# A change to a kernel

A Trainium2 kernel in raw Bass. Each change is traced through the code before it is run; then its result is given, and at the end why.

## The inputs

From the reference program:

~~~python
D_MODEL = 1024
BATCH = 1
SEQ = 512
DEPTH = 1
CHUNK = 64
N_META = 16
EPS = 1e-6
D_MIX = D_MODEL
M_HEADS = 4
M_HEAD_DIM = (D_MIX // 2) // M_HEADS
M_WIDTH = M_HEADS * M_HEAD_DIM
CONV_W = 4
F_HEADS = 8
F_HEAD_DIM = (D_MIX - M_WIDTH) // F_HEADS
F_WIDTH = F_HEADS * F_HEAD_DIM
Q_BLOCK = 128
PROJ_SIZES = (M_WIDTH, M_WIDTH, M_WIDTH, M_WIDTH, M_HEADS, M_HEADS, F_WIDTH, F_WIDTH, F_WIDTH, F_HEADS)
PROJ_DIM = 4 * M_WIDTH + 2 * M_HEADS + 3 * F_WIDTH + F_HEADS
PEER_HEADS = 8
N_KEYS = 128
N_EXPERTS = N_KEYS * N_KEYS
PEER_TOPK = 16
PEER_QDIM = 256
PEER_HALF = PEER_QDIM // 2
PEER_TOKEN_BLOCK = 128
D_FF = 2816
FOURIER_GROUPS = 8
FOURIER_GROUP_DIM = 64
D_FOURIER = FOURIER_GROUPS * FOURIER_GROUP_DIM
D_SCONV = 512
SCONV_WIDTH = 3
DN_HEADS = 4
DN_HEAD_DIM = 128
D_DN = DN_HEADS * DN_HEAD_DIM
DN_CONV_WIDTH = 3
N_BRANCH = 3
PROJ_SIZES_2 = (D_FOURIER, 3 * D_SCONV, 3 * D_DN, D_DN, 2 * DN_HEADS, 2 * DN_HEADS, N_BRANCH * D_MODEL)
def setup_inputs(seed=0):
    out = dict(first_inputs(seed))
    for name, value in second_inputs(seed + 1).items():
        if name != "x":
            out[name + "_2"] = value
    return out
def setup_inputs(seed=0):
    import zlib
    import numpy as np
    out = dict(_drawn_inputs(seed))
    spreads = {}
    factors = {'b_igate': 8.0,
     'm_out_norm': 4.64,
     'f_q_norm': 8.0,
     'f_k_norm': 8.0,
     'norm_ffn': 5.503,
     'dn_norm_2': 4.165}
    for name, (base, spread) in spreads.items():
        noise = np.random.default_rng([zlib.crc32(name.encode()), seed]).standard_normal(out[name].shape)
        drawn = base * np.exp(spread * noise) if base else spread * noise
        out[name] = __import__('jax').numpy.asarray(drawn.astype(out[name].dtype))
    for name, factor in factors.items():
        out[name] = (out[name] * factor).astype(out[name].dtype)
    return out
~~~

## The kernel

This version passes the check below. Parts that the changes do not touch are left out, as marked.

~~~python
from contextlib import ExitStack
import numpy as np
import concourse.bass as bass
from concourse import mybir
ALU = mybir.AluOpType
ACT = mybir.ActivationFunctionType
AX = mybir.AxisListType
F32 = mybir.dt.float32
F32R = mybir.dt.float32r
U32 = mybir.dt.uint32
P = 128
D = 1024
META = 16
T = 512
# ... lines 15 to 19 left out
TB = [(b * P, min(P, L - b * P)) for b in range((L + P - 1) // P)]
MH, FH, FD = 4, 8, 64
# ... lines 22 to 31 left out
WIDE = 512
# ... lines 33 to 85 left out
class Steps:
    def __init__(self, sem, names, looped=False):
        self.sem, self.names, self.looped = sem, list(names), looped
        self.index = {n: i for i, n in enumerate(self.names)}
        assert len(self.index) == len(self.names)
    def at(self, eng, name, turn=0):
        v = turn * len(self.names) + (self.index[name] + (1 if self.looped else 0))
        if not isinstance(v, int) or v > 0:
            eng.wait_ge(self.sem, v)
    def done(self, ins):
        ins.then_inc(self.sem, 1)
# ... lines 97 to 100 left out
    cols = w.shape[2]
# ... lines 102 to 111 left out
    cols = w.shape[2]
# ... lines 113 to 116 left out
class Splitter:
    def __init__(self, nc, e, name, parts=2, hi=None, lo=None):
        self.nc, self.e, self.base, self.parts = nc, e, e.base[name], parts
        self.cols = e.w[name].shape[2]
        self.h, self.l = hi, lo
    def hi(self, act, it, k, dst=None, free=None):
        e = self.e
        act.wait_ge(e.slot_full[k % SLOTS], it * 16 + 16 * ((self.base + k) // SLOTS + 1))
        act.wait_ge(e.tiles_used, it * SLOTS + (self.base + k + 5 - self.parts))
        self.nc.scalar.activation(self.h[:, k % self.parts, 0:self.cols], e.ring[:, k % SLOTS, 0:self.cols],
                                  ACT.Copy).then_inc(e.hi_done, 1)
    def lo(self, dve, it, k):
        e = self.e
        dve.wait_ge(e.hi_done, it * SLOTS + (self.base + k + 1))
# ... lines 131 to 133 left out
    def wait(self, pe, it, k):
        pe.wait_ge(self.e.lo_done, it * SLOTS + (self.base + k + 1))
# ... lines 136 to 154 left out
def phase_linear(nc, e, name, nxt, src, n, evac, parts):
# ... lines 156 to 159 left out
    def store(eng, it, k):
        eng.wait_ge(e.tiles_used, it * SLOTS + (wt.base + k + 5))
        evac[1](it, k, e.ps[:, 2 * k:2 * k + 2, 0:HL]).then_inc(taken, 1)
# ... lines 163 to 192 left out
def phase_norm(nc, e, tag, src, gain, dst, tail=None):
    by_act, by_dve, sum_done = e.sem(f"{tag}_by_act"), e.sem(f"{tag}_by_dve"), e.sem(f"{tag}_sum")
# ... lines 195 to 198 left out
    with nc.Block() as block:
        @block.scalar
        def _(act):
            for c in range(0, DC, 2):
                if c >= 4:
                    act.wait_ge(sum_done, c - 3)
                nc.scalar.activation(e.sq[:, c % 4], src[:, c], ACT.Square).then_inc(by_act, 1)
            act.wait_ge(sum_done, DC)
            nc.scalar.activation(halves(e.r0), e.ps[:, 0:2, 0:HL], ACT.Sqrt, bias=e.eps[:, 0:1],
                                 scale=1.0 / D).then_inc(by_act, 1)
            if tail is None:
                for c in range(DC):
                    act.wait_ge(by_dve, first + c + 1)
                    nc.scalar.activation(dst[0][:, c], tmp[:, c % 4], ACT.Copy).then_inc(by_act, 1)
        @block.tensor
        def _(pe):
            for c in range(DC):
                pe.wait_ge(by_dve if c % 2 else by_act, c // 2 + 1)
# ... lines 217 to 221 left out
        def _(dve):
            for c in range(1, DC, 2):
                if c >= 4:
                    dve.wait_ge(sum_done, c - 3)
                nc.vector.tensor_tensor(e.sq[:, c % 4], src[:, c], src[:, c], ALU.mult).then_inc(by_dve, 1)
            dve.wait_ge(by_act, first)
            nc.vector.reciprocal(e.r1, e.r0).then_inc(by_dve, 1)
            dve.wait_ge(by_dve, first)
            for c in range(DC):
                if tail is None and c >= 4:
                    dve.wait_ge(spent, c - 3)
                nc.vector.scalar_tensor_tensor(out=tmp[:, c % 4], in0=src[:, c], scalar=gain[:, c:c + 1], in1=e.r1,
                                               op0=ALU.mult, op1=ALU.mult).then_inc(by_dve, 1)
                if tail is not None:
                    dve.wait_ge(by_dve, first + c + 1)
# ... lines 237 to 239 left out
        def _(pool):
            if tail is None:
                for c in range(DC):
                    pool.wait_ge(by_act, first + c + 1)
                    nc.gpsimd.tensor_tensor(dst[1][:, c], tmp[:, c % 4], dst[0][:, c].bitcast(F32),
                                            ALU.subtract).then_inc(spent, 1)
def phase_split(nc, e, tag, src, dst):
    rounded = e.sem(f"{tag}_hi")
    with nc.Block() as block:
        @block.scalar
        def _(act):
            for i in range(len(src)):
                nc.scalar.activation(dst[0][:, i], src[i], ACT.Copy).then_inc(rounded, 1)
# ... lines 253 to 262 left out
def phase_head_norm(nc, e, tag, tiles, per, scale, gains, outs=None, mul=None):
# ... lines 264 to 267 left out
    rows = 16
    at = slice(SPREAD_AT, SPREAD_AT + rows)
    pick, spread = (e.c[f"{x}_pair" if per == 2 else f"{x}_all"] for x in ("pick", "spread"))
    with nc.Block() as block:
        @block.scalar
        def _(act):
# ... lines 274 to 278 left out
            nc.scalar.activation(halves(e.r0[at]), e.ps[at, 0:2, 0:HL], ACT.Sqrt, bias=e.eps[at, 0:1],
                                 scale=scale).then_inc(squares, 1)
# ... lines 281 to 298 left out
        def _(dve):
            dve.wait_ge(squares, n + 1)
            nc.vector.reciprocal(e.r1[at], e.r0[at]).then_inc(scaled, 1)
            for i in range(n):
                dve.wait_ge(sums, n + i + 1)
                r = e.ps[:, 2 + 2 * (i % 3):4 + 2 * (i % 3), 0:HL]
                for o, g in zip(outs[i] if outs else [tiles[i]], gains[i]):
                    ap = nc.vector.scalar_tensor_tensor(out=halves(o), in0=halves(tiles[i]), scalar=g, in1=r,
                                                        op0=ALU.mult, op1=ALU.mult)
                ap.then_inc(scaled, 1)
                if mul is not None and i % 2:
                    dve.wait_ge(scaled, i + 2)
                    nc.vector.tensor_tensor(tiles[i], tiles[i], mul[i], ALU.mult)
        @block.gpsimd
        def _(pool):
            for i in range(0, n if mul is not None else 0, 2):
                pool.wait_ge(scaled, i + 2)
                nc.gpsimd.tensor_tensor(tiles[i], tiles[i], mul[i], ALU.mult).then_inc(gated, 1)
def phase_conv_silu(nc, e, tag, tiles, taps):
    k = len(taps[0])
    st = [Steps(e.sem(f"{tag}{b}"), [f"tap{j}" for j in range(k)] + ["silu"]) for b in range(2)]
    with nc.Block() as block:
        @block.vector
        def _(dve):
            for i in range(len(tiles)):
                x, out, s = tiles[i], e.sq[:, i % 2], st[i % 2]
                for j, (d, w) in enumerate(taps[i]):
                    s.at(dve, f"tap{j}", i // 2)
                    if d == 0:
                        nc.vector.tensor_scalar(out, x, w, None, ALU.mult).then_inc(s.sem, 1)
                    else:
                        o = out[:, -d:L] if d < 0 else out[:, 0:L - d]
                        xi = x[:, 0:L + d] if d < 0 else x[:, d:L]
                        nc.vector.scalar_tensor_tensor(out=o, in0=xi, scalar=w, in1=o, op0=ALU.mult,
# ... lines 333 to 339 left out
def phase_values(nc, e, nxt, src, vt, parts):
    name = "w_v"
    out, taken = e.sem("v_out"), e.sem("v_taken")
    nb = len(TB)
    wt = Splitter(nc, e, name, 4, *parts)
    flat = src.flat
    with nc.Block() as block:
# ... lines 347 to 350 left out
        def _(pe):
            for it in range(2):
                wt.wait(pe, it, SLOTS - 1)
                for b, (t0, rows) in enumerate(TB):
# ... lines 355 to 365 left out
        def _(act):
            for k in range(SLOTS):
                wt.hi(act, 0, k)
            for it in range(2):
                for b, (t0, rows) in enumerate(TB):
                    if b < nb - 1:
                        act.wait_ge(out, it * (nb - 1) + b + 1)
                    else:
                        act.wait_ge(e.tiles_used, e.base[name] + SLOTS * (it + 1) + 4)
                    nc.scalar.activation(vt[0:rows, b, it * WIDE:(it + 1) * WIDE], e.ps[0:rows, b, :],
                                         ACT.Copy).then_inc(taken, 1)
# ... lines 377 to 391 left out
def phase_gates1(nc, e, src, g, raw, parts):
    st = Steps(e.sem("g1"), ["hi", "lo", "z", "bias", "abs", "exp", "ln", "min", "lf", "cum", "a", "runmax", "at", "evac"])
    with nc.Block() as block:
# ... lines 395 to 398 left out
        def _(pe):
# ... lines 400 to 408 left out
            for b, (t0, rows) in enumerate(TB):
# ... lines 410 to 415 left out
        def _(act):
            act.wait_ge(e.sems["wg1_in"], 16)
            nc.scalar.activation(parts[0], raw, ACT.Copy).then_inc(st.sem, 1)
            st.at(act, "bias")
            nc.scalar.activation(halves(g.raw), e.ps[0:16, 0:2, 0:HL], ACT.Identity,
                                 bias=e.p["bias1"][0:16]).then_inc(st.sem, 1)
            st.at(act, "abs")
            nc.scalar.activation(g.t1, g.raw, ACT.Abs).then_inc(st.sem, 1)
            st.at(act, "exp")
            nc.scalar.activation(g.t2, g.t1, ACT.Exp, scale=-1.0).then_inc(st.sem, 1)
            st.at(act, "ln")
            nc.scalar.activation(g.t1, g.t2, ACT.Ln, bias=e.one[0:16]).then_inc(st.sem, 1)
        @block.vector
        def _(dve):
# ... lines 430 to 436 left out
            nc.vector.tensor_tensor_scan(g.cum, e.ones_row[0:16], g.t2, 0.0, ALU.mult, ALU.add).then_inc(st.sem, 1)
# ... lines 438 to 443 left out
            st.at(dve, "evac")
            nc.vector.tensor_copy(g.acol[:, 0:4], e.ps[:, 4, 0:16].rearrange("p (b h) -> p b h", h=4))
            nc.vector.tensor_copy(g.acol[0:16, 4], e.ps[0:16, 4, 16:20]).then_inc(st.sem, 1)
def pieces(t0):
    return [(a, b) for a, b in ((t0, WIDE), (WIDE, L)) if a < b]
def counts(order):
    return {step: i + 1 for i, step in enumerate(order)}
def phase_mlstm(nc, e, g, q, k, vt, y):
    nb = len(TB)
    heads = range(MH)
    by_pe, by_act, by_dve = e.sem("ml_pe"), e.sem("ml_act"), e.sem("ml_dve")
    fills = [(h, x) for h in heads for x in ["nm"] + list(range(nb)) + ["guard"]]
    pe_order = []
    for u, (h, x) in enumerate(fills):
        pe_order.append(("fill", h, x))
        if x == "guard" and h == MH - 1:
            pe_order.append(("sum", h, nb - 1))
        elif x == "nm" and h:
            pe_order.append(("sum", h - 1, nb - 1))
        elif x in range(1, nb):
            pe_order.append(("sum", h, x - 1))
    act_order, dve_order = [("nm", 0)], [("diag", 0)]
    for h in heads:
        more = h + 1 < MH
        act_order += [("exp", h, sb) for sb in range(nb)] + [("guard", h)] + [("nm", h + 1)] * more + [("abs", h)]
        dve_order += ([("weigh", h, sb) for sb in range(nb)] + [("diag", h + 1)] * more +
                      [("max", h), ("recip", h), ("out", h)])
    pe_at, act_at, dve_at = counts(pe_order), counts(act_order), counts(dve_order)
    et, pt, nm = e.sq[:, 0:2], e.sq[:, 2:4], e.et
    num, den = 2048, 3072
    psf, c = e.psf, e.c
    slot = {f: 1024 * (u % 2) for u, f in enumerate(fills)}
    with nc.Block() as block:
        @block.tensor
        def _(pe):
            def fill(h, x):
                u, at = fills.index((h, x)), slot[h, x]
                if u >= 2:
                    h0, x0 = fills[u - 2]
                    if x0 in ("nm", "guard"):
                        pe.wait_ge(by_act, act_at[x0, h0])
                    else:
                        pe.wait_ge(by_dve, dve_at["weigh", h0, x0])
                if x == "nm":
                    for a, b in pieces(0):
                        mm = nc.tensor.matmul(psf[:, at + a:at + b], c["bc_nm"][0:4, h * P:(h + 1) * P],
                                              g.rmax[:, a:b])
                elif x == "guard":
                    for a, b in pieces(0):
                        nc.tensor.matmul(psf[:, at + a:at + b], c["bc_nm"][0:4, h * P:(h + 1) * P], g.rmax[:, a:b],
                                         start=True, stop=False)
                        mm = nc.tensor.matmul(psf[:, at + a:at + b], c["bc_nf"][0:16, h * P:(h + 1) * P],
                                              g.cum[:, a:b], start=False, stop=True)
                else:
                    t0, rows = TB[x]
                    for a, b in pieces(t0):
                        mm = nc.tensor.matmul(psf[0:rows, at + a:at + b], k[:, h, t0:t0 + rows], q[:, h, a:b])
                mm.then_inc(by_pe, 1)
            def add(h, sb):
                t0, rows = TB[sb]
                pe.wait_ge(by_dve, dve_at["weigh", h, sb])
                if sb == 0 and h:
                    pe.wait_ge(by_dve, dve_at["out", h - 1])
                last = sb == nb - 1
                for a, b in pieces(t0):
                    end = last if b == L else sb == nb - 2
                    nc.tensor.matmul(psf[:, num + a:num + b], vt[0:rows, sb, h * P:(h + 1) * P],
                                     pt[0:rows, sb % 2, a:b], start=(sb == 0), stop=end)
                    mm = nc.tensor.matmul(psf[:, den + a:den + b], c["ones"][0:rows], pt[0:rows, sb % 2, a:b],
                                          start=(sb == 0), stop=end)
                mm.then_inc(by_pe, 1)
            for what, h, x in pe_order:
                if what == "fill":
# ... lines 517 to 520 left out
        def _(act):
            def maxima(h):
                act.wait_ge(by_pe, pe_at["fill", h, "nm"])
                if h:
                    act.wait_ge(by_dve, dve_at["diag", h - 1])
                at = slot[h, "nm"]
                nc.scalar.activation(nm, psf[:, at:at + L], ACT.Copy).then_inc(by_act, 1)
            maxima(0)
            for h in heads:
                for sb, (t0, rows) in enumerate(TB):
                    act.wait_ge(by_dve, dve_at["weigh", h, sb - 2] if sb >= 2 else dve_at["diag", h])
                    if h and sb < 2:
                        act.wait_ge(by_dve, dve_at["weigh", h - 1, nb - 1])
                    ex = nc.scalar.activation(et[0:rows, sb % 2, t0:t0 + rows], e.dg[0:rows, t0:t0 + rows], ACT.Exp,
                                              bias=g.acol[0:rows, sb, h:h + 1])
                    if t0 + rows < L:
                        act.wait_ge(by_act, act_at["nm", h])
                        ex = nc.scalar.activation(et[0:rows, sb % 2, t0 + rows:L], nm[0:rows, t0 + rows:L],
                                                  ACT.Exp, bias=g.acol[0:rows, sb, h:h + 1])
                    ex.then_inc(by_act, 1)
                at = slot[h, "guard"]
                act.wait_ge(by_pe, pe_at["fill", h, "guard"])
                if h:
                    act.wait_ge(by_dve, dve_at["out", h - 1])
                nc.scalar.activation(e.r0, psf[:, at:at + L], ACT.Exp).then_inc(by_act, 1)
                if h + 1 < MH:
                    maxima(h + 1)
                act.wait_ge(by_pe, pe_at["sum", h, nb - 1])
                nc.scalar.activation(e.r1, psf[:, den:den + L], ACT.Abs).then_inc(by_act, 1)
        @block.vector
        def _(dve):
            def diagonal(h):
                dve.wait_ge(by_act, act_at["nm", h])
                for t0, rows in TB:
                    dg = nc.vector.tensor_tensor(e.dg[0:rows, t0:t0 + rows], nm[0:rows, t0:t0 + rows],
                                                 c["below"][0:rows, 0:rows], ALU.add)
                dg.then_inc(by_dve, 1)
            diagonal(0)
            for h in heads:
                for sb, (t0, rows) in enumerate(TB):
                    dve.wait_ge(by_act, act_at["exp", h, sb])
                    dve.wait_ge(by_pe, pe_at["fill", h, sb])
                    if sb >= 2 or h:
                        dve.wait_ge(by_pe, pe_at[("sum", h, sb - 2) if sb >= 2 else ("sum", h - 1, nb - 1)])
                    at = slot[h, sb]
                    nc.vector.scalar_tensor_tensor(out=pt[0:rows, sb % 2, t0:L], in0=psf[0:rows, at + t0:at + L],
                                                   scalar=float(P) ** -0.5, in1=et[0:rows, sb % 2, t0:L],
                                                   op0=ALU.mult, op1=ALU.mult).then_inc(by_dve, 1)
                if h + 1 < MH:
                    diagonal(h + 1)
                dve.wait_ge(by_act, act_at["abs", h])
                nc.vector.tensor_tensor(e.r0, e.r0, e.r1, ALU.max).then_inc(by_dve, 1)
                dve.wait_ge(by_dve, dve_at["max", h])
                nc.vector.reciprocal(e.r1, e.r0).then_inc(by_dve, 1)
# ... lines 575 to 593 stand in the diff
                    diag = z == t0 + rows
                    nc.tensor.matmul(o, qz[:, h, t0:t0 + rows], k[:, h // 2, a:z], start=True, stop=False)
                    mm = nc.tensor.matmul(o, c["bc_fox"][0:16, h * P:h * P + rows], g.cum[:, a:z], start=False,
                                          stop=not diag)
# ... lines 598 to 631 stand in the diff
                                             c["ident"][0:rows, 0:rows])
# ... lines 633 to 683 stand in the diff
        e.sem(x) for x in ("keys_in", "q_done", "scored", "ranked", "dropped"))
    wt = Splitter(nc, e, name, 2, *w)
    n, nb = 2 * PH, T // P
    loops = n // SLOTS
    with nc.Block() as block:
        @block.sync
        def _(sp):
            sp.dma_start(keys, e.w["keys"]).then_inc(keys_in, 16)
            stream(e, sp, name, nxt)
        @block.tensor
        def _(pe):
            pe.sem_inc(q_done, SLOTS)
            pe.sem_inc(dropped, SLOTS)
            pe.sem_inc(scored, SLOTS)
            def query(it, k):
                wt.wait(pe, it, k)
                pe.wait_ge(q_done, it * SLOTS + (k + 1))
                for c in range(DC):
                    for j, (part, lhsT) in enumerate(((0, wt.h), (1, wt.h), (0, wt.l))):
                        mm = nc.tensor.matmul(e.ps[:, k % SLOTS, :], lhsT[:, k % 2, c * P:(c + 1) * P],
                                              src[part][:, c, META:L], start=(c == 0 and j == 0),
                                              stop=(c == DC - 1 and j == 2))
                mm.then_inc(e.tiles_used, 1)
            def scores(it, k):
                pe.wait_ge(q_done, it * SLOTS + (k + 1 + SLOTS))
                pe.wait_ge(dropped, it * SLOTS + (k + 1))
                for b in range(nb):
                    mm = nc.tensor.matmul(e.ps[:, 4 + k, b * P:(b + 1) * P], q[:, k, b * P:(b + 1) * P],
                                          keys[:, it * SLOTS + k])
                mm.then_inc(scored, 1)
            def tile(it, k, more):
                if more:
                    query(it, k + 1)
                scores(it, k)
            query(0, 0)
            pe.wait_ge(keys_in, 16)
            run_tiles(pe, loops, tile)
        @block.scalar
        def _(act):
            wt.hi(act, 0, 0)
            def tile(it, k, more):
                if more:
                    wt.hi(act, it, k + 1)
                act.wait_ge(e.tiles_used, it * SLOTS + (wt.base + k + 5))
                act.wait_ge(scored, it * SLOTS + (k + 1))
                nc.scalar.activation(q[:, k], e.ps[:, k, :], ACT.Copy).then_inc(q_done, 1)
# ... lines 730 to 760 left out
def phase_topk(nc, e, val, idx, idxf, k):
    names = ["cand", "max1", "idx1", "drop", "max2", "idx2", "split", "cvt", "change", "choose", "ranks",
             "eq", "exp", "mul", "red", "recip", "gate", "turn", "tevac"]
    nb = T // P
    st = [Steps(e.sem(f"topk{b}"), names) for b in range(2)]
    psf, c = e.psf, e.c
    with nc.Block() as block:
        @block.tensor
        def _(pe):
            for n in range(nb):
                s, base = st[n % 2], (n % 2) * 2048
                s.at(pe, "turn", n // 2)
                for j, x in enumerate((k[n % 2].row, k[n % 2].col, k[n % 2].gate)):
                    mm = nc.tensor.transpose(psf[:, base + j * P:base + (j + 1) * P],
# ... lines 775 to 777 left out
        def _(act):
            def turned(n):
                s = st[n % 2]
                s.at(act, "tevac", n // 2)
                for j, x in enumerate((e.rowT, e.colT, e.gateT)):
                    base = (n % 2) * 2048 + j * P
                    cp = nc.scalar.activation(x[:, n * P:(n + 1) * P], psf[:, base:base + P], ACT.Copy)
                cp.then_inc(s.sem, 1)
            for n in range(nb):
                s, b = st[n % 2], k[n % 2]
                s.at(act, "exp", n // 2)
                nc.scalar.activation(b.gate, b.gate, ACT.Exp).then_inc(s.sem, 1)
                if n:
                    turned(n - 1)
            turned(nb - 1)
        @block.gpsimd
        def _(pool):
            for n in range(nb):
# ... lines 796 to 798 left out
                for j, x in enumerate((b.eq_row, b.eq_col)):
                    ins = nc.gpsimd.tensor_tensor(
                        x, x, ids[:, :, j].unsqueeze(2).broadcast_to([P, PH, TOPK, TOPK]), ALU.mult)
                ins.then_inc(s.sem, 1)
        @block.vector
        def _(dve):
# ... lines 805 to 810 left out
            def rank(n):
# ... lines 812 to 843 left out
                V.scalar_tensor_tensor(out=a2, in0=a1, scalar=float(CA), in1=a2, op0=ALU.is_ge, op1=ALU.mult)
                V.scalar_tensor_tensor(out=b2, in0=a1, scalar=float(CA), in1=b2, op0=ALU.is_ge,
                                       op1=ALU.mult).then_inc(s.sem, 1)
# ... lines 847 to 854 left out
            def gates(n):
                s, b, u = st[n % 2], k[n % 2], n // 2
                s.at(dve, "red", u)
                V.tensor_reduce(b.row, b.eq_row, AX.X, ALU.add)
                V.tensor_reduce(b.col, b.eq_col, AX.X, ALU.add)
                V.tensor_reduce(b.tot, b.gate, AX.X, ALU.add).then_inc(s.sem, 1)
                s.at(dve, "recip", u)
                V.reciprocal(b.rec, b.tot).then_inc(s.sem, 1)
                s.at(dve, "gate", u)
                V.tensor_tensor(b.gate, b.gate, b.rec.unsqueeze(2).broadcast_to([P, PH, TOPK]),
                                ALU.mult).then_inc(s.sem, 1)
# ... lines 866 to 874 left out
def phase_gate_table(nc, e, b):
# ... lines 876 to 880 left out
    with nc.Block() as block:
        @block.vector
        def _(dve):
            with dve.Fori(0, turns) as it:
                for k in range(GR):
                    dve.wait_ge(outer, it * GR + (k + 1))
                    for t in range(GT):
                        col = it * (GR * GT) + (k * GT + t)
                        oh = nc.vector.tensor_scalar(b.rows[:, k, t], e.c["iota"], e.rowT[:, bass.ds(col, 1)],
                                                     e.gateT[:, bass.ds(col, 1)], ALU.is_equal, ALU.mult)
# ... lines 891 to 932 left out
        def _(act):
            act.sem_inc(stored, GR)
            def columns(it, n):
                act.wait_ge(outer, it * GR + (n + 1))
                for t in range(GT):
                    col = it * (GR * GT) + (n * GT + t)
                    off = nc.scalar.activation(b.cols[:, n % GR, t], e.c["iota"], ACT.Abs,
                                               bias=e.colT[:, bass.ds(col, 1)], scale=-1.0)
                off.then_inc(act_offset, 1)
                act.wait_ge(act_offset, it * (GR // 4) + (n // 4 + 1))
                nc.scalar.activation(b.cols[:, n % GR], b.cols[:, n % GR], ACT.Relu, bias=e.one,
                                     scale=-1.0).then_inc(hot_act, 1)
            columns(0, 1)
            columns(0, 5)
            for blk in range(nblk):
                if blk >= 2:
                    act.wait_ge(saved[blk % 2], 16 * (blk // 2))
                def body(it, more):
                    for k in range(GR):
                        act.wait_ge(outer, it * GR + (blk * GN + k + GR + 1))
                        nc.scalar.activation(
                            b.table[:, blk % 2].rearrange("p i t -> p t i")[:, bass.ds(it * (GR * GT) + k * GT, GT), :],
                            e.ps[:, k, :].rearrange("p (t i) -> p t i", t=GT), ACT.Copy).then_inc(stored, 1)
# ... lines 956 to 968 left out
def phase_experts(nc, e, nxt, x, b):
    name = "w_uv"
    hidden_done, gelu_done, weighed, rounded, ready, mixed, added = (
        e.sem(x) for x in ("hidden_done", "gelu_done", "weighed", "w_rounded", "w_ready", "mixed", "added"))
    g_in = [e.sem(f"g_in{p}") for p in range(2)]
    base = e.base[name]
    ng = NK // 2
    def hi(act, it, k, dst):
        act.wait_ge(e.slot_full[k % SLOTS], it * 32 + 16 * ((base + k) // SLOTS + 1))
        nc.scalar.activation(dst, e.ring[:, k % SLOTS, 0:D], ACT.Copy).then_inc(e.hi_done, 1)
    def lo(dve, it, k, dst, high):
        dve.wait_ge(e.hi_done, it * 8 + (base + k + 1))
# ... lines 981 to 987 left out
    with nc.Block() as block:
# ... lines 989 to 999 left out
        def _(pe):
            pe.sem_inc(mixed, 16)
            def hidden(it, p):
                for k in range(2):
                    pe.wait_ge(e.lo_done, it * 8 + (base + 4 * p + k + 1 - (2 if p else 0)))
# ... lines 1005 to 1011 left out
            def mix(it, p, last):
                pe.wait_ge(e.lo_done, it * 8 + (base + 4 * p + (4 if last else 6)))
                pe.wait_ge(ready, it * 4 + (2 * p + 2 + 4))
                for o in range(DC):
                    pe.wait_ge(added, it * 16 + (8 * p + o + 1))
                    col = slice(o * P, (o + 1) * P)
                    for i in range(2):
                        for j, (v, w) in enumerate(((b.vh, b.wh), (b.vh, b.wl), (b.vl, b.wh))):
                            mm = nc.tensor.matmul(e.ps[:, 4 + o % 4, :], v[:, 2 * p + i, col], w[:, 2 * p + i],
                                                  start=(i == 0 and j == 0), stop=(i == 1 and j == 2))
                    mm.then_inc(mixed, 1)
# ... lines 1023 to 1028 left out
            pe.wait_ge(mixed, ng * DC + 16)
# ... lines 1030 to 1032 left out
        def _(act):
# ... lines 1034 to 1039 left out
            def round_w(it, p):
                for k in range(2):
                    act.wait_ge(weighed, it * 4 + (2 * p + k + 1 + 4))
                    if k == 0:
                        act.wait_ge(mixed, it * 16 + (8 * p + 8))
                    nc.scalar.activation(b.wh[:, 2 * (p % 2) + k], b.gelu[:, k], ACT.Copy).then_inc(rounded, 1)
# ... lines 1046 to 1054 left out
            def body(it, p, last, more):
                act.wait_ge(mixed, it * 16 + (8 * p + 8))
# ... lines 1057 to 1066 left out
        def _(dve):
# ... lines 1068 to 1070 left out
            def weigh(it, p):
                dve.wait_ge(g_in[p % 2], it * 16 + 16 * (p // 2 + 1))
                for k in range(2):
                    dve.wait_ge(gelu_done, it * 4 + (2 * p + k + 5))
                    y = b.gelu[:, k].rearrange("p (b t) -> p b t", t=GB)
                    nc.vector.tensor_tensor(y, y, b.g[:, p % 2, :, k], ALU.mult).then_inc(weighed, 1)
# ... lines 1077 to 1081 left out
            def add(it, p, o):
                dve.wait_ge(mixed, it * 16 + (8 * p + o + 17))
# ... lines 1084 to 1113 left out
def phase_ffn_up(nc, e, name, nxt, src, g, parts):
# ... lines 1115 to 1118 left out
    with nc.Block() as block:
# ... lines 1120 to 1130 left out
        def _(act):
            act.sem_inc(a_taken, 2)
            wt.hi(act, 0, 0)
            def tile(it, k, more):
# ... lines 1135 to 1137 left out
                if k % 2 == 0:
                    act.wait_ge(e.tiles_used, it * SLOTS + (wt.base + k + 5))
# ... lines 1140 to 1142 left out
                else:
                    act.wait_ge(b_taken, it * 2 + (j + 3))
                    nc.scalar.activation(g[0][:, it * 2 + j], prod[:, j], ACT.Copy).then_inc(rounded, 1)
            run_tiles(act, loops, tile)
        @block.vector
        def _(dve):
            dve.sem_inc(b_taken, 2)
            wt.lo(dve, 0, 0)
            def tile(it, k, more):
# ... lines 1152 to 1154 left out
                if k % 2:
                    dve.wait_ge(e.tiles_used, it * SLOTS + (wt.base + k + 5))
                    dve.wait_ge(a_taken, it * 2 + (j + 3))
                    dve.wait_ge(spent, it * 2 + (j + 1))
                    nc.vector.tensor_tensor(halves(prod[:, j]), e.ps[:, 4 * j + 2:4 * j + 4, 0:HL],
                                            halves(act_of[:, j]), ALU.mult).then_inc(b_taken, 1)
# ... lines 1161 to 1169 left out
def phase_sconv(nc, e, z):
    w = e.p["sconv"]
    st = [Steps(e.sem(f"sconv{b}"), ["mul", "t1", "t0", "t2", "out"]) for b in range(2)]
# ... lines 1173 to 1194 left out
def phase_fourier(nc, e, z, dl, pm):
    loaded, one, one_out = e.sem("dft_in"), e.sem("dft_1"), e.sem("dft_1out")
    two, two_out = e.sem("dft_2"), e.sem("dft_2out")
    items = [(b, i) for b in range(len(TB)) for i in range(4)]
    cs = e.consts[:, CONST_COLS["dft_c"][0]:CONST_COLS["dft_c"][0] + 2 * P]
    with nc.Block() as block:
# ... lines 1201 to 1204 left out
        def _(pe):
# ... lines 1206 to 1211 left out
            pe.wait_ge(one_out, len(items))
# ... lines 1213 to 1223 left out
        def _(act):
            for n, (b, i) in enumerate(items):
                rows = TB[b][1]
                act.wait_ge(one, n + 1)
                nc.scalar.activation(pm[0:rows, b, i], e.ps[0:rows, n % 4, 0:2 * P], ACT.Copy).then_inc(one_out, 1)
            for i in range(4):
                act.wait_ge(two, i + 1)
                nc.scalar.activation(halves(z[:, i]), e.ps[:, 4 + 2 * (i % 2):6 + 2 * (i % 2), 0:HL],
                                     ACT.Copy).then_inc(two_out, 1)
def phase_gates2(nc, e, src, g, raw, parts):
    st = Steps(e.sem("g2"), ["hi", "lo", "z", "raw", "alog", "sig", "abs", "exp", "ln", "pos", "sp", "g", "cum", "back", "cols",
                             "evac", "ecol", "nbeta", "nbe"])
    with nc.Block() as block:
# ... lines 1237 to 1251 left out
        def _(act):
            act.wait_ge(e.sems["wg2_in"], 16)
            nc.scalar.activation(parts[0], raw, ACT.Copy).then_inc(st.sem, 1)
            A = nc.scalar.activation
            st.at(act, "raw")
            A(halves(g.raw), e.ps[0:16, 0:2, 0:HL], ACT.Identity, bias=e.p["dt"][0:16]).then_inc(st.sem, 1)
            st.at(act, "alog")
            A(g.ea, e.p["alog"][0:16], ACT.Exp).then_inc(st.sem, 1)
# ... lines 1260 to 1264 left out
            A(g.t2, g.t1, ACT.Exp, scale=-1.0).then_inc(st.sem, 1)
            st.at(act, "ln")
            A(g.t1, g.t2, ACT.Ln, bias=e.one[0:16]).then_inc(st.sem, 1)
            st.at(act, "ecol")
            A(g.nbe, g.gcol, ACT.Exp).then_inc(st.sem, 1)
        @block.vector
        def _(dve):
# ... lines 1272 to 1279 left out
            V.tensor_scalar(g.t1, g.t2, g.ea, -1.0, ALU.mult, ALU.mult).then_inc(st.sem, 1)
# ... lines 1281 to 1296 left out
            V.tensor_scalar(g.nbcol, g.bcol, -1.0, None, ALU.mult).then_inc(st.sem, 1)
            st.at(dve, "nbe")
            V.tensor_tensor(g.nbe, g.nbe, g.nbcol, ALU.mult).then_inc(st.sem, 1)
def phase_deltanet(nc, e, g, z, w, out):
# ... lines 1301 to 1303 left out
    st = [Steps(e.sem(f"dn{d}"), names, looped=True) for d in range(2)]
# ... lines 1305 to 1308 left out
    at = {}
# ... lines 1310 to 1449 left out
def phase_merge(nc, e, name, nxt, src, y, out, tmp, first, parts):
# ... lines 1451 to 1454 left out
    with nc.Block() as block:
# ... lines 1456 to 1468 left out
        def _(act):
            wt.hi(act, 0, 0)
            def tile(it, k, more):
                if more:
                    wt.hi(act, it, k + 1)
                act.wait_ge(e.tiles_used, it * SLOTS + (wt.base + k + 5))
# ... lines 1475 to 1479 left out
        def _(dve):
            dve.sem_inc(done, 2)
            wt.lo(dve, 0, 0)
            def tile(it, k, more):
# ... lines 1484 to 1488 left out
                if first:
                    nc.vector.tensor_tensor(halves(o), halves(tmp[:, k % 2]), z, ALU.mult).then_inc(done, 1)
                else:
                    nc.vector.tensor_tensor(halves(tmp[:, k % 2]), halves(tmp[:, k % 2]), z,
                                            ALU.mult).then_inc(prod, 1)
# ... lines 1494 to 1502 left out
    def __init__(self, region, at=0):
# ... lines 1504 to 1543 left out
def hybrid_kernel(nc, w, out, stop=None):
    with ExitStack() as ctx:
        e = Env()
        e.w, e.sems = w, {}
        def sem(name):
            e.sems[name] = ctx.enter_context(nc.semaphore(name))
            return e.sems[name]
# ... lines 1551 to 1554 left out
        e.sem = sem
# ... lines 1556 to 1567 left out
        e.psf = e.ps.rearrange("p b n -> p (b n)")
# ... lines 1569 to 1573 left out
        e.base, nxt = {}, {}
        at = 0
        for i, (name, n, _) in enumerate(STREAMS):
# ... lines 1577 to 1598 left out
        with ExitStack() as outer:
# ... lines 1600 to 1616 left out
            with ExitStack() as inner:
                sb = space(inner)
                a = Arena(sb("attend", FH * L + len(TB) * 4 * P + 5 * L + 2 * len(TB) * P + 8))
                qz = a.take(FH, L)
                yt = a.take(len(TB), 4 * P)
# ... lines 1622 to 1647 left out
        with ExitStack() as outer:
            hn = Pair(space(outer), "hn2", DC)
            phase_norm(nc, e, "n2", e.h, e.p["norm_ffn"], hn)
            with ExitStack() as mid:
                sb = space(mid)
                turned = sb("turned", 3, T)
# ... lines 1654 to 1813 left out
        for at, p in parts:
# ... lines 1815 to 1884 left out
~~~

## The check

Each version is built for the chip and then run in the instruction-level simulator with its race detector on. The run must end, and the outputs must be finite and agree with the reference within bounds. A version can fail by a data race, a semaphore race, a deadlock, NaN or inf, wrong values, a read of memory that it has not written, or a refusal by the build. The simulator fills memory that was never written with NaN and refuses most reads of bytes that still belong to an earlier tile. The race detector takes semaphore waits and drains, with what follows from them, as order. Queue order serves between TensorE's matmuls and transposes, except in the row-tile case below; on another engine it does not order a compute instruction's write after an earlier compute instruction's read, whatever the distance. It also counts as data races, when nothing orders them, two engines on one PSUM bank and 32-partition quadrant, reads included; two matmuls from different row tiles of one tiling mode into one bank and quadrant; and two Pool instructions in which different Q7 cores both read or both write the same 16 partitions, the cores being counted from each operand's start partition. A wait on an engine's compute instruction covers its earlier compute instructions. Most reads of SBUF or PSUM bytes last written under another tensor's name are refused, padding included.

## Change 1, to the kernel above

~~~diff
--- before.py
+++ after.py
@@ -575,19 +575,29 @@
                 dve.wait_ge(by_dve, dve_at["recip", h])
                 nc.vector.tensor_tensor(y[:, h], psf[:, num:num + L], e.r1, ALU.mult).then_inc(by_dve, 1)
 def phase_fox(nc, e, g, qz, k, vt, yt, yT):
-    st = [Steps(e.sem(f"fox{b}"), ["scores", "max", "neg", "exp", "recip", "turn", "evac", "mix", "out"])
-          for b in range(2)]
     items = [(h, b) for b in range(len(TB)) for h in range(FH)]
+    ni = len(items)
     scale = float(FD) ** -0.5
     psf, c = e.psf, e.c
+    by_pe, by_act, by_dve = e.sem("fox_pe"), e.sem("fox_act"), e.sem("fox_dve")
+    pe_order, act_order, dve_order = [], [], []
+    for n in range(-1, ni + 1):
+        pe_order += [(x, m) for x, m in (("scores", n + 1), ("mix", n - 1), ("turn", n)) if 0 <= m < ni]
+        act_order += [(x, m) for x, m in (("exp", n + 1), ("evac", n)) if 0 <= m < ni]
+        dve_order += [(x, m) for x, m in (("max", n + 1), ("neg", n + 1), ("recip", n), ("out", n - 1)) if 0 <= m < ni]
+    pe_at, act_at, dve_at = counts(pe_order), counts(act_order), counts(dve_order)
     tr = Steps(e.sem("fox_turn"), ["turn", "evac"])
+    turned = 2048
+    def place(n):
+        h, b = items[n]
+        return h, b, TB[b][0], TB[b][1], (n % 2) * 1024, 3072 + (n % 2) * WIDE
     with nc.Block() as block:
         @block.tensor
         def _(pe):
             def scores(n):
-                (h, b), s, base = items[n], st[n % 2], (n % 2) * 2048
-                t0, rows = TB[b]
-                s.at(pe, "scores", n // 2)
+                h, b, t0, rows, base, _ = place(n)
+                if n >= 2:
+                    pe.wait_ge(by_act, act_at["exp", n - 2])
                 for a, z in [(x, y) for x, y in ((0, WIDE), (WIDE, L)) if x < t0 + rows]:
                     z = min(z, t0 + rows)
                     o = psf[0:rows, base + a:base + z]
@@ -598,34 +608,38 @@
                     if diag:
                         mm = nc.tensor.matmul(psf[0:rows, base + t0:base + t0 + rows], c["ident"][0:rows, 0:rows],
                                               c["above"][0:rows, 0:rows], start=False, stop=True)
-                mm.then_inc(s.sem, 1)
+                mm.then_inc(by_pe, 1)
             def turn(n):
-                (h, b), s, base = items[n], st[n % 2], (n % 2) * 2048 + 1024
-                s.at(pe, "turn", n // 2)
-                rows = TB[b][1]
+                h, b, t0, rows, _, _ = place(n)
+                pe.wait_ge(by_act, act_at["exp", n])
+                if n:
+                    pe.wait_ge(by_act, act_at["evac", n - 1])
                 for j in range(b + 1):
                     cols = TB[j][1]
-                    mm = nc.tensor.transpose(psf[0:cols, base + j * P:base + j * P + rows],
+                    mm = nc.tensor.transpose(psf[0:cols, turned + j * P:turned + j * P + rows],
                                              e.fp[0:rows, n % 2, j * P:j * P + cols], c["ident"][0:rows, 0:rows])
-                mm.then_inc(s.sem, 1)
+                mm.then_inc(by_pe, 1)
             def mix(n):
-                (h, b), s, base = items[n], st[n % 2], (n % 2) * 2048
-                s.at(pe, "mix", n // 2)
-                rows = TB[b][1]
+                h, b, t0, rows, _, base = place(n)
+                pe.wait_ge(by_act, act_at["evac", n])
+                if n >= 2:
+                    pe.wait_ge(by_dve, dve_at["out", n - 2])
                 for j in range(b + 1):
                     cols = TB[j][1]
                     mm = nc.tensor.matmul(psf[0:rows, base:base + FD], e.fpT[0:cols, n % 2, j, 0:rows],
                                           vt[0:cols, j, WIDE + h * FD:WIDE + (h + 1) * FD],
                                           start=(j == 0), stop=(j == b))
-                mm.then_inc(s.sem, 1)
-            for n in range(0, len(items), 2):
-                for f in (scores, turn, mix):
-                    f(n)
-                    f(n + 1)
+                mm.then_inc(by_pe, 1)
+            for what, n in pe_order:
+                if what == "scores":
+                    scores(n)
+                elif what == "turn":
+                    turn(n)
+                else:
+                    mix(n)
             for i in range(4):
                 if i == 0:
-                    for s in st:
-                        pe.wait_ge(s.sem, len(s.names) * (len(items) // 2))
+                    pe.wait_ge(by_dve, len(dve_order))
                 tr.at(pe, "turn", i)
                 for b, (t0, rows) in enumerate(TB):
                     mm = nc.tensor.transpose(psf[:, t0:t0 + rows], yt[0:rows, b, i * P:(i + 1) * P],
@@ -633,51 +647,53 @@
                 mm.then_inc(tr.sem, 1)
         @block.scalar
         def _(act):
-            for n0 in range(0, len(items), 2):
-                for n in (n0, n0 + 1):
-                    (h, b), s, base = items[n], st[n % 2], (n % 2) * 2048
-                    t0, rows = TB[b]
-                    s.at(act, "exp", n // 2)
-                    nc.scalar.activation(e.fp[0:rows, n % 2, 0:t0 + rows], psf[0:rows, base:base + t0 + rows], ACT.Exp,
-                                         bias=e.fmx[0:rows, n % 2, 1:2], scale=scale,
-                                         accum_out=e.fmx[0:rows, n % 2, 2:3]).then_inc(s.sem, 1)
-                for n in (n0, n0 + 1):
-                    (h, b), s, base = items[n], st[n % 2], (n % 2) * 2048 + 1024
-                    t0, rows = TB[b]
-                    s.at(act, "evac", n // 2)
-                    if b:
-                        cp = nc.scalar.activation(e.fpT[:, n % 2, 0:b, 0:rows],
-                                                  psf[:, base:base + b * P].rearrange("p (j t) -> p j t", t=P)[:, :, 0:rows],
-                                                  ACT.Copy)
-                    cp = nc.scalar.activation(e.fpT[0:rows, n % 2, b, 0:rows], psf[0:rows, base + t0:base + t0 + rows],
-                                              ACT.Copy)
-                    cp.then_inc(s.sem, 1)
+            def exp(n):
+                h, b, t0, rows, base, _ = place(n)
+                act.wait_ge(by_dve, dve_at["neg", n])
+                if n >= 2:
+                    act.wait_ge(by_pe, pe_at["turn", n - 2])
+                nc.scalar.activation(e.fp[0:rows, n % 2, 0:t0 + rows], psf[0:rows, base:base + t0 + rows], ACT.Exp,
+                                     bias=e.fmx[0:rows, n % 2, 1:2], scale=scale,
+                                     accum_out=e.fmx[0:rows, n % 2, 2:3]).then_inc(by_act, 1)
+            def evac(n):
+                h, b, t0, rows, _, _ = place(n)
+                act.wait_ge(by_pe, pe_at["turn", n])
+                if n >= 2:
+                    act.wait_ge(by_pe, pe_at["mix", n - 2])
+                if b:
+                    nc.scalar.activation(e.fpT[:, n % 2, 0:b, 0:rows],
+                                         psf[:, turned:turned + b * P].rearrange("p (j t) -> p j t", t=P)[:, :, 0:rows],
+                                         ACT.Copy)
+                nc.scalar.activation(e.fpT[0:rows, n % 2, b, 0:rows], psf[0:rows, turned + t0:turned + t0 + rows],
+                                     ACT.Copy).then_inc(by_act, 1)
+            for what, n in act_order:
+                if what == "exp":
+                    exp(n)
+                else:
+                    evac(n)
             for i in range(4):
                 tr.at(act, "evac", i)
                 nc.scalar.activation(yT[:, i], psf[:, 0:L], ACT.Copy).then_inc(tr.sem, 1)
         @block.vector
         def _(dve):
-            for n0 in range(0, len(items), 2):
-                for n in (n0, n0 + 1):
-                    (h, b), s, base = items[n], st[n % 2], (n % 2) * 2048
-                    t0, rows = TB[b]
-                    m = e.fmx[0:rows, n % 2]
-                    s.at(dve, "max", n // 2)
-                    nc.vector.tensor_reduce(m[:, 0:1], psf[0:rows, base:base + t0 + rows], AX.X, ALU.max).then_inc(s.sem, 1)
-                    s.at(dve, "neg", n // 2)
-                    nc.vector.tensor_scalar(m[:, 1:2], m[:, 0:1], -scale, None, ALU.mult).then_inc(s.sem, 1)
-                for n in (n0, n0 + 1):
-                    (h, b), s = items[n], st[n % 2]
-                    rows = TB[b][1]
-                    m = e.fmx[0:rows, n % 2]
-                    s.at(dve, "recip", n // 2)
-                    nc.vector.reciprocal(m[:, 3:4], m[:, 2:3]).then_inc(s.sem, 1)
-                for n in (n0, n0 + 1):
-                    (h, b), s, base = items[n], st[n % 2], (n % 2) * 2048
-                    rows = TB[b][1]
-                    s.at(dve, "out", n // 2)
-                    nc.vector.tensor_scalar(yt[0:rows, b, h * FD:(h + 1) * FD], psf[0:rows, base:base + FD],
-                                            e.fmx[0:rows, n % 2, 3:4], None, ALU.mult).then_inc(s.sem, 1)
+            for what, n in dve_order:
+                h, b, t0, rows, base, mixed = place(n)
+                m = e.fmx[0:rows, n % 2]
+                if what == "max":
+                    dve.wait_ge(by_pe, pe_at["scores", n])
+                    nc.vector.tensor_reduce(m[:, 0:1], psf[0:rows, base:base + t0 + rows], AX.X,
+                                            ALU.max).then_inc(by_dve, 1)
+                elif what == "neg":
+                    dve.wait_ge(by_dve, dve_at["max", n])
+                    nc.vector.tensor_scalar(m[:, 1:2], m[:, 0:1], -scale, None, ALU.mult).then_inc(by_dve, 1)
+                elif what == "recip":
+                    dve.wait_ge(by_act, act_at["exp", n])
+                    nc.vector.reciprocal(m[:, 3:4], m[:, 2:3]).then_inc(by_dve, 1)
+                else:
+                    dve.wait_ge(by_pe, pe_at["mix", n])
+                    dve.wait_ge(by_dve, dve_at["recip", n])
+                    nc.vector.tensor_scalar(yt[0:rows, b, h * FD:(h + 1) * FD], psf[0:rows, mixed:mixed + FD],
+                                            m[:, 3:4], None, ALU.mult).then_inc(by_dve, 1)
 def phase_queries(nc, e, nxt, src, w, keys, q, val, idx, rest):
     name = "w_pq"
     keys_in, q_done, scored, ranked, dropped = (
~~~

### Trace

1. The hunks in order.
- Setup: the two `Steps` semaphores become `by_pe`, `by_act`, `by_dve`. Three order lists are built with `counts`, along with `turned = 2048` and `place(n)`.
- PE `scores`: writes psf at (n%2)*1024.
- PE `turn`: one region at 2048. `mix`: 3072 + (n%2)*512. The driver follows `pe_order`, and the final drain waits on `len(dve_order)`.
- ACT: `exp` and `evac` follow `act_order`. They touch psf, fp, fpT and fmx columns 1 and 2.
- DVE: one loop over `dve_order`. It touches fmx columns 0, 1 and 3, psf and yt.

2. Sizes. T = 512 and META = 16; the last TB block is (512, 16), so L = 528. Five blocks by eight heads give ni = 40, and items 32 to 39 have b = 4, rows 16. A bank is 512 fp32 columns. Scores take banks 0-1 (even n) or 2-3 (odd n). `turned` takes 2048 to 2575, banks 4-5. Mix takes bank 6 or 7, 64 columns. All lie within 4096, and no two uses share a bank. The accesses stay on the same engines as before, and no DMA or Pool instruction touches PSUM.

3. The orders by hand.
- PE: scores0; scores1, turn0; scores2, mix0, turn1; ...; trip 38: scores39, mix37, turn38; trip 39: mix38, turn39; trip 40: mix39.
- ACT: exp0; exp1, evac0; ...; trip 38: exp39, evac38; trip 39: evac39.
- DVE: max0, neg0; max1, neg1, recip0; max2, neg2, recip1, out0; ...; trip 38: max39, neg39, recip38, out37; trip 39: recip39, out38; trip 40: out39.
Each listed entry increments its engine's semaphore exactly once: `mm.then_inc` on the last matmul, and on ACT only the second evacuation copy. So `counts` matches the increments, with 160 on DVE. Each semaphore has one incrementing engine, so no wait can be met by a different engine's increment.

4. Can the orders lock? Scores(n+1) needs exp(n-1), which needs neg(n-1) and turn(n-3), all earlier. Turn(n) needs exp(n) and evac(n-1). Exp(n) needs neg(n), which DVE issues in trip n-1 before recip(n-1) and out(n-2). Evac(n) needs turn(n) and mix(n-2). Mix(n) needs evac(n) and out(n-2). Out(n-1) needs mix(n-1), which PE issues in trip n behind scores(n+1), whose exp(n-1) is ready. At the end, mix39 needs evac39 and out37, both available. No cycle is found.

5. PSUM reuse. Does scores(n) overwrite a bank still being read? It waits exp(n-2); exp(n-2) waited `dve_at["neg", n - 2]`, and neg waited max, so both readers have finished. Turn(n) waits evac(n-1), the only reader of banks 4-5. Mix(n) waits out(n-2), the reader of that mix bank. The final transposes into banks 0-1 wait `len(dve_order)` = 160, which through out39 and mix39 covers every evac and exp. Successive i go through `tr`. No bank conflict is left.

6. fp and fpT. Exp(n) overwrites fp[n%2] after `pe_at["turn", n - 2]`; turn(n) reads it after exp(n). The columns read, up to t0+rows, are the columns written. Evac(n) overwrites fpT[n%2] after `pe_at["mix", n - 2]`. For j < b, cols is 128, so the full-partition copy reads only freshly transposed data; the last block reads only `0:rows`. This closes.

7. fmx column 0: max(n) overwrites what neg(n-2) read on the same engine. Queue order does not serve there, but max(n) waits scores(n), which waits exp(n-2), which waited neg(n-2). Column 1: neg(n) overwrites exp(n-2)'s bias, covered by the same chain through max(n). Column 2: exp(n) overwrites recip(n-2)'s input. It waits neg(n), and recip(n-2) stands in DVE trip n-2, before neg(n) in trip n-1, so that count covers it. All three close.

8. fmx column 3: recip(n) writes `m[:, 3:4]`, and out(n-2) reads it as the pointer scalar from the same n%2 slot. What orders out(n-2) before recip(n)? The lines on recip are only `dve.wait_ge(by_act, act_at["exp", n])`. Exp(n) waits neg(n), and neg(n) precedes out(n-2) in trip n-1, so that does not cover it. For a middle trip, n = 10: DVE trip 9 ends with out8, then trip 10 is max11, neg11, recip10. Neg11 executes `dve.wait_ge(by_dve, dve_at["max", 11])`, a count that includes out8's increment. Recip10 follows that wait on the queue, so the overwrite is ordered by accident of neg(n+1).

9. Trip n = 39: `0 <= m < ni` drops max40 and neg40, so the order is ..., recip38, out37, recip39, out38. Recip39 is directly behind out37. Both use slot 1, rows 16, fmx[0:16, 1, 3:4]. The last DVE self-waits before recip39 are neg39's wait for max39, which stands before out37, and out37's own wait for recip37, which says nothing about out37's completion.

10. Could exp39 cover out37 indirectly? Exp39 waits neg39 (before out37) and turn37. Earlier ACT work is exp38 and evac37; evac37 waits turn37 and mix35. On PE, turn37 follows mix36, which waits out34. The only PE wait on out37 is in mix39, issued last of all; mix38 waits out36. So no chain from out37's completion reaches recip39. Recip39 does wait for neg39, which orders it behind recip37's write, but not behind out37's read.

11. Does queue order save it? The check says that on engines other than TensorE it does not order a compute instruction's write after an earlier compute instruction's read, at any distance. The Trainium skill's VectorE page describes a flush after each op, yet warns that the flush is not a visibility fence; the detector's rule decides. The same place at n = 38: neg39 stands before recip38 and waits past out36, so it closes. Only n = 39 is open.

12. Weighing. Banks, the fp buffers, counts and progress all close. The remaining fault is the write by recip39 of fmx[0:16, 1, 3:4] against out37's read, two adjacent DVE instructions with no wait between them that covers the first. It is structural, present on every schedule. The values would probably come out right, so a data race report is forecast as the first failure.

Verdict before the run: it fails with a data race (chance of passing: 8 in 100).

### Result

The version failed with a data race.

~~~text
RaceCondition: Single-core race (core 0)
WRITE(attend) without proper synchronization with prior op READ(attend) which is DVE instruction #315, but this WRITE is only synchronized with DVE instructions through #313.
Prior Instruction I-3255 : DVE TensorScalarPtr wait:S[fox_dve]>=152 out=[dt.float32@attend_set+6592:[[10712, 16], [1, 64]]] in=[dt.float32@ps_set+3584:[[4096, 16], [1, 64]], dt.float32@attend_set+9127:[[10712, 16], [1, 1]]] op0=AluOpType.mult reverse0=False op1=AluOpType.bypass reverse1=False apply_transpose=False is_tensor_scalar_addr=False is_scalar_tensor_tensor=False is_tensor_tensor_scan=False negate_second_output=False  update:S[fox_dve]++1
Current Instruction I-3257 : DVE Reciprocal wait:S[fox_act]>=78 out=[dt.float32@attend_set+9127:[[10712, 16], [1, 1]]] in=[dt.float32@attend_set+9126:[[10712, 16], [1, 1]]]  update:S[fox_dve]++1
~~~

## Trying a fix

Steps 9 to 12 found this fault. The prior instruction waits `fox_dve` >= 152, recip37's count, so #315 is out37; the current one waits `fox_act` >= 78, so it is recip39. Cover stops at #313, neg39. Recip must itself wait for `dve_at["out", n - 2]`.

~~~diff
--- before.py
+++ after.py
@@ -689,4 +689,6 @@
                 elif what == "recip":
                     dve.wait_ge(by_act, act_at["exp", n])
+                    if n >= 2:
+                        dve.wait_ge(by_dve, dve_at["out", n - 2])
                     nc.vector.reciprocal(m[:, 3:4], m[:, 2:3]).then_inc(by_dve, 1)
                 else:
~~~

Recip39 now waits for count 157, which out37 itself increments, so its overwrite follows the read. Out(n-2) always stands in DVE trip n-1, ahead of recip(n) in trip n, so the wait asks only for an earlier instruction on that queue and cannot lock. No count changes. The remaining risk is a fault hidden behind this one, in the last mixes or the final transposes; the waits printed there appear to close. Chance of passing: 93 in 100.

The patched version passed the check.

The run confirms that this wait removes the reported race and that no other fault stops the version; the patched version was not run on a chip. The patch cures the fault. For items 2 to 38 the wait repeats an order that the next item's `neg` already lends; at item 39 it adds the missing one. It gives up no overlap that the check allows and no part of the change.

## Why change 1 failed

The check's rule decides: outside TensorE, queue order does not order a compute instruction's write after an earlier compute instruction's read, so a column reused that way needs a wait or a drain that, directly or through others, covers the reader.

Before the change, `s.at(dve, "recip", n // 2)` waited on the slot's own running count, which included the previous turn's `out`. The new order lists took that wait away without putting one in its place.

Chip harm is unsettled: the Trainium skill's VectorE page describes a flush between ops but adds that an op that is not held starts earlier.

The trace in hindsight. The forecast of a data race was right. Steps 8 to 10 decided it, by running a middle trip and then trip 39. Step 10 contains a slip: "The only PE wait on out37 is in mix39, issued last of all" is false. The final drain, `pe.wait_ge(by_dve, len(dve_order))`, waits for 160 and so also covers out37's 157, and the yT transposes follow mix39. Both come too late to order recip39, so the finding stands. The patched version, which adds only this wait, shows that the checker accepts the bank, fp, fpT and progress steps. Step 1's list of the fmx columns that DVE touches leaves out column 2, which `recip` reads; step 7 does count it. Step 12's guess that the values "would probably come out right" was not tested by the failing run, which stopped at the race.

To carry over. When a software-pipelined order replaces per-slot counters, run the last trips by hand for each reused buffer: an ordering lent by the next item's instruction vanishes when the pipeline drains.
